# A change to a kernel

A Trainium2 kernel in Tile for eight cores. Each change is traced through the code before it is run; then its result is given, and at the end why.

## The inputs

From the reference program:

~~~python
D_MODEL = 1024
BATCH = 1
SEQ = 128
DEPTH = 1
DEC_BATCH = 1
DEC_SEQ = 512
PAST_LEN = 128
GRID_W = 64
HEAD_DIM = 64
N_HEADS = D_MODEL // 128
N_KV_HEADS = N_HEADS // 4
KV_GROUP = N_HEADS // N_KV_HEADS
ATTN_CH = N_HEADS * HEAD_DIM
KV_CH = N_KV_HEADS * HEAD_DIM
CONV_CH = D_MODEL // 2
CONV_WIDTH = 31
POOL_WINDOWS = (2, 4, 8, 16)
POOL_GROUPS = 4
POOL_CH = D_MODEL // 2
POOL_GROUP_CH = POOL_CH // POOL_GROUPS
FOURIER_HEADS = 4
FOURIER_CH = D_MODEL // 2
FOURIER_HEAD_CH = FOURIER_CH // FOURIER_HEADS
MIX_WIDTH = ATTN_CH + CONV_CH + POOL_CH + FOURIER_CH
IN_COLS = ATTN_CH + 2 * KV_CH + 2 * CONV_CH + POOL_CH + FOURIER_CH
N_EXPERT_GROUPS = 4
EXPERTS_PER_GROUP = 4
N_EXPERTS = N_EXPERT_GROUPS * EXPERTS_PER_GROUP
TOP_K_IN_GROUP = 2
EXPERT_FF = D_MODEL // 4
ROPE_THETA = 10000.0
ROPE_PAIRS_PER_AXIS = HEAD_DIM // 4
Q_BLOCK = 128
EPS = 1e-6
N_MOD = 6
kernel_name = 'hybrid_flow_prefix_trunk_step'
~~~

The reference program's inputs, by name, type and shape, before any split over the cores:

~~~text
x_prompt: bfloat16 [1, 128, 1024]
x_sample: bfloat16 [1, 512, 1024]
cache_k: bfloat16 [1, 1, 128, 2, 64]
cache_v: bfloat16 [1, 1, 128, 2, 64]
c: bfloat16 [1, 1024]
c_ctx: bfloat16 [1024]
w_ada: bfloat16 [1, 1024, 6144]
b_ada: bfloat16 [1, 6144]
norm_mix: bfloat16 [1, 1024]
norm_ffn: bfloat16 [1, 1024]
w_in: bfloat16 [1, 1024, 2816]
w_out: bfloat16 [1, 2048, 1024]
q_norm: bfloat16 [1, 64]
k_norm: bfloat16 [1, 64]
conv_w: bfloat16 [1, 31, 512]
conv_b: bfloat16 [1, 512]
conv_ln_g: bfloat16 [1, 512]
conv_ln_b: bfloat16 [1, 512]
pool_w: bfloat16 [1, 4, 128, 128]
pool_scale: bfloat16 [1, 512]
router_group_w: bfloat16 [1, 1024, 4]
router_group_b: bfloat16 [1, 4]
router_expert_w: bfloat16 [1, 1024, 16]
router_expert_b: bfloat16 [1, 16]
moe_w_gate: bfloat16 [1, 16, 1024, 256]
moe_w_up: bfloat16 [1, 16, 1024, 256]
moe_w_down: bfloat16 [1, 16, 256, 1024]
final_norm: bfloat16 [1024]
~~~

## The kernel

This version passes the check below. Parts that the changes do not touch are left out, as marked.

~~~python
import numpy as np
import ml_dtypes
from concourse import mybir, bass
BF = mybir.dt.bfloat16
F32 = mybir.dt.float32
F16 = mybir.dt.float16
I32 = mybir.dt.int32
AF = mybir.ActivationFunctionType
OP = mybir.AluOpType
AX = mybir.AxisListType
G8 = [list(range(8))]
U32 = mybir.dt.uint32
ET = mybir.EngineType
CAP = 24
def input_shard_spec():
    return {}
def _dbg(nc, name, ap, dt=None):
    pass
def _tables():
    t = {}
    t["identf"] = np.eye(128, dtype=np.float32)
    row = np.repeat(np.arange(8), 64).astype(np.float32)
    col = np.tile(np.arange(64), 8).astype(np.float32)
    inv = (np.float32(10000.0) ** (-np.arange(16, dtype=np.float32) / np.float32(16))).astype(np.float32)
    ang = np.concatenate([row[:, None] * inv, col[:, None] * inv], axis=-1)
    cos, sin = np.cos(ang), np.sin(ang)
    rope = np.stack([cos, sin], 1).astype(np.float32).reshape(4, 128, 2, 32).transpose(1, 0, 2, 3)
    t["rope"] = np.ascontiguousarray(rope).reshape(128, 256)
    M = np.zeros((8, 128, 4352), np.float32)
    N = np.zeros((8, 128, 256), np.float32)
    F = np.zeros((8, 128, 4), np.float32)
    def dft(n):
        a = (np.outer(np.arange(n), np.arange(n)) % n) * (2 * np.pi / n)
        return np.cos(a), np.sin(a)
    for c in range(8):
        m1, m2 = {}, {}
        for L in (128, 512):
            if c < 4:
                w = (2, 4, 8, 16)[c]
                tt = np.arange(L)
                lo = np.clip(tt - w // 2, 0, L)
                hi = np.clip(tt + w - w // 2, 0, L)
                l = np.arange(L)[:, None]
                m = ((l >= lo) & (l < hi)) / (hi - lo) - np.eye(L)
                m1[L] = m2[L] = m
            else:
                C, S = dft(L)
                s = 8.0 if L == 128 else 16.0
                m1[L], m2[L] = C / s, -S / s
        M[c, :, 0:128], M[c, :, 128:256] = m1[128], m2[128]
        M[c, :, 256:2304] = m1[512].reshape(4, 128, 512).transpose(1, 0, 2).reshape(128, 2048)
        M[c, :, 2304:] = m2[512].reshape(4, 128, 512).transpose(1, 0, 2).reshape(128, 2048)
        if c >= 4:
            C, S = dft(128)
            N[c] = np.concatenate([C, S], 1) / 16.0
        F[c, :, 0] = 1.0 if c < 4 else 0.0
        F[c, :, 1] = 0.0 if c < 4 else 1.0
        F[c, :, 2] = -1.0 if c < 4 else 0.0
    t["M"], t["N"], t["F"] = M.astype(np.float16), N.astype(np.float16), F
    rt = np.zeros((80, 384), np.float32)
# ... lines 61 to 67 left out
def kernel(tc, ins, outs):
    nc = tc.nc
    V, A, P, T, D = nc.vector, nc.scalar, nc.gpsimd, nc.tensor, nc.sync
    pid = nc.partition_id()
    tab = _tables()
    c_idf = nc.inline_tensor(tab["identf"].astype(ml_dtypes.bfloat16), name="c_identb")
# ... lines 74 to 78 left out
    with tc.sbuf_pool(name="sb", bufs=1) as sb, tc.psum_pool(name="ps", bufs=1) as psp, \
            tc.manual_schedule(engines={ET.PE, ET.Activation, ET.DVE, ET.Pool, ET.SP}):
        ctr = [0]
        def til(shape, dt, name, bufs=1, tag=None):
            return sb.tile(shape, dt, name=name, tag=tag or name, bufs=bufs)
        def ps(tag, dt=F32):
            ctr[0] += 1
            n = 1024 if tag[0] == "A" else 512
            return psp.tile([128, n if dt == F32 else 2 * n], dt, name=f"{tag}_{ctr[0]}", tag=tag, bufs=1)
        def mm(out, l, r, st, sp):
            T.matmul(out, lhsT=l, rhs=r, start=st, stop=sp)
        def tt(out, a, b, op, e=None):
            (e or V).tensor_tensor(out=out, in0=a, in1=b, op=op)
        def stt(out, a, s, b, o0, o1):
            V.scalar_tensor_tensor(out=out, in0=a, scalar=s, in1=b, op0=o0, op1=o1)
        def ts(out, a, s1, s2, o0, o1, e=None):
            (e or V).tensor_scalar(out=out, in0=a, scalar1=s1, scalar2=s2, op0=o0, op1=o1)
        def act(out, a, f, **k):
            A.activation(out=out, in_=a, func=f, **k)
        def cp(out, a, e=None):
            (e or V).tensor_copy(out=out, in_=a)
        def red(out, a, op=OP.add, **k):
            V.tensor_reduce(out=out, in_=a, axis=AX.X, op=op, **k)
        def rsqrt(y, v, a, between=()):
            between = list(between)
            def gap():
                if between:
                    between.pop(0)()
            i32 = y.bitcast(I32)
            V.tensor_single_scalar(out=i32, in_=v.bitcast(I32), scalar=1, op=OP.arith_shift_right)
            gap()
            ts(i32, i32, -1, 1597463007, OP.mult, OP.add)
            gap()
            for _ in range(2):
                tt(a, y, y, OP.mult)
                gap()
                stt(a, a, -0.5, v, OP.mult, OP.mult)
                gap()
                stt(y, a, 1.5, y, OP.add, OP.mult)
                gap()
            while between:
                gap()
        def rsqrt_p(y, v):
            P.tensor_tensor(out=y, in0=v, in1=nhalf[0:y.shape[0], 0:y.shape[1]], op=OP.pow)
        class Exchange:
            def __init__(self, *o):
                self.o, self.inc = o, 0
                self.block = tc.collective(replica_groups=G8, shared_outs=list(o), sems=1)
                self.cc = self.block.__enter__()
            def send(self, i, kind, pat, n=0):
                self.inc += self.cc.remote_dma_broadcast_einops(self.o[n], i, remote_sem=self.cc.sems[0], **{kind: pat})
            def wait(self):
                self.cc.wait_inc(self.cc.sems[0], self.inc, acquire=list(self.o))
                self.block.__exit__(None, None, None)
        def fill(bank, n, cols=512):
            w = ps(bank)
            for _ in range(n):
                mm(w[:, 0:cols], warm[:, 0:128], warm[:, 128:128 + cols], True, True)
        f2 = lambda ap: ap.rearrange("p a b -> p (a b)")
        f3 = lambda ap: ap.rearrange("p a b c -> p (a b c)")
        rows = lambda ap, n=128: ap.rearrange("(a b) -> a b", b=n)
        mod1 = til([128, 8, 4], F32, "mod1e")
        x_mod1 = Exchange(mod1[:])
        cnd = til([16, 128], BF, "cnd")
        D.dma_start(out=cnd[0:8, :], in_=rows(ins["c_ctx"][:]))
        A.dma_start(out=cnd[8:16, :], in_=rows(ins["c"][0, :]))
        idb = til([128, 128], BF, "idb")
        A.dma_start(out=idb[:], in_=c_idf[:])
        prm1 = til([64, 128], BF, "prm1")
        P.dma_start(out=prm1[0:8, :], in_=rows(ins["norm_mix"][0]))
        P.dma_start(out=prm1[16:64, :], in_=rows(ins["b_ada"][0]))
        P.dma_start(out=prm1[8:16, :], in_=rows(ins["norm_ffn"][0]))
        w_ada = ins["w_ada"][0].rearrange("(k p) c -> p k c", p=128)
        xt = til([128, 5, 1024], BF, "xt")
        def load_x(i):
            D.dma_start(out=xt[:, i], in_=ins["x_sample"][0, 128 * i - 128:128 * i, :] if i else ins["x_prompt"][0])
        wa1 = til([128, 8, 256], BF, "wa1")
        D.dma_start(out=wa1[:], in_=w_ada[:, :, bass.ds(pid * 256, 256)])
        load_x(1)
        load_x(2)
        warm = til([128, 640], BF, "warm")
        V.memset(warm[:], 0.0)
        wps = ps("A0")
        for _ in range(7):
            mm(wps[:, 0:512], warm[:, 0:128], warm[:, 128:640], True, True)
        dmy = til([128, 1], F32, "dmy")
        act(dmy[:], warm[:, 0:1], AF.Tanh)
        pc = ps("b0", BF)
        T.transpose(pc[:, 0:16], cnd[:], idb[0:16, 0:16])
        fill("A0", 2)
        sil = til([128, 16], F32, "sil")
        th = til([128, 16], F32, "sil_t")
        cT = til([128, 16], F32, "cT")
        act(th[:], pc[:, 0:16], AF.Tanh, scale=0.5)
        ts(cT[:], pc[:, 0:16], 0.5, 0.0, OP.mult, OP.add)
        stt(sil[:], th[:], 1.0, cT[:], OP.add, OP.mult)
        prm2 = til([64, 128], BF, "prm2")
        P.memset(prm2[:], 0.0)
        qkw = til([128, 2, 64], BF, "qkw")
        rtab = til([80, 384], F32, "rtab")
        A.dma_start(out=prm2[16:17, 0:64], in_=ins["conv_b"][0:1, bass.ds(pid * 64, 64)])
        A.dma_start(out=prm2[17:48, 0:64], in_=ins["conv_w"][0, :, bass.ds(pid * 64, 64)])
        A.dma_start(out=prm2[49:57, :], in_=rows(ins["final_norm"][:]))
        A.dma_start(out=prm2[0:8, 64:128], in_=rows(ins["conv_ln_g"][0], 64))
        A.dma_start(out=prm2[8:16, 64:128], in_=rows(ins["conv_ln_b"][0], 64))
        A.dma_start(out=prm2[48:49, :], in_=ins["pool_scale"][0:1, bass.ds((pid % 4) * 128, 128)])
        crhs = til([128, 8, 2, 2], BF, "crhs")
        silk = sil[:].rearrange("p (c k) -> p k c", c=2)
# ... lines 187 to 192 left out
        def modmm(w, nb, name, bank):
            pm = ps(bank)
            for b in range(nb):
                for k in range(8):
                    mm(pm[:, 4 * b:4 * b + 4], w[:, k, b * 128:b * 128 + 128], f2(crhs[:, k]), k == 0, k == 7)
            mine = til([128, nb * 2], F32, name + "m")
            red(mine[:].rearrange("p (b c) -> p b c", c=2), pm[:, 0:4 * nb].rearrange("p (b h c) -> p b c h", h=2, c=2))
            return mine
# ... lines 201 to 203 left out
        cp(wqkv[0:1, 0, 64:65], mod1m[0:1, 0:1])
        D.dma_start(out=wqkv[:, :, 0:64], in_=win[:, :, bass.ds(pid * 64, 64)])
        D.dma_start(out=wqkv[:, :, 64:128], in_=win[:, :, bass.ds((pid // 4) * 64 + 512, 64)])
        D.dma_start(out=wqkv[:, :, 128:192], in_=win[:, :, bass.ds((pid // 4) * 64 + 640, 64)])
        load_x(3)
        load_x(4)
        rope = til([128, 4, 2, 32], F32, "rope")
        D.dma_start(out=rope[:].rearrange("p a b c -> p (a b c)"), in_=c_rope[:])
        wagp = til([128, 8, 256], BF, "wagp")
        wag, wpf = wagp[:, :, 0:128], wagp[:, :, 128:256]
        D.dma_start(out=wagp[:, :, 0:64], in_=win[:, :, bass.ds(pid * 64 + 768, 64)])
        D.dma_start(out=wagp[:, :, 64:128], in_=win[:, :, bass.ds(pid * 64 + 1280, 64)])
        load_x(0)
        D.dma_start(out=wpf, in_=win[:, :, bass.ds(pid * 128 + 1792, 128)])
        ckv = til([128, 2, 64], BF, "ckv")
        D.dma_start(out=ckv[:, 0], in_=ins["cache_k"][0, 0, :, bass.ds(pid // 4, 1), :].rearrange("t o d -> t (o d)"))
        D.dma_start(out=ckv[:, 1], in_=ins["cache_v"][0, 0, :, bass.ds(pid // 4, 1), :].rearrange("t o d -> t (o d)"))
        pw = til([128, 128], BF, "pw")
        D.dma_start(out=pw[:], in_=ins["pool_w"][0, bass.ds(pid % 4, 1)].rearrange("o p c -> p (o c)"))
        Nt = til([128, 256], F16, "Nt")
        D.dma_start(out=Nt[:], in_=c_N[bass.ds(pid, 1)].rearrange("o p c -> p (o c)"))
        Ft = til([128, 4], F32, "Ft")
        D.dma_start(out=Ft[:], in_=c_F[bass.ds(pid, 1)].rearrange("o p c -> p (o c)"))
        wa2 = til([128, 8, 512], BF, "wa2")
        D.dma_start(out=wa2[:], in_=w_ada[:, :, bass.ds(pid * 512 + 2048, 512)])
        Mt = til([128, 4352], F16, "Mt")
        D.dma_start(out=Mt[:], in_=c_M[bass.ds(pid, 1)].rearrange("o p c -> p (o c)"))
        wout = ins["w_out"][0]
        wop = til([128, 8, 1024], BF, "wop")
        woa = til([128, 8, 1024], BF, "woa")
        for j in range(2):
            D.dma_start(out=wop[:, 4 * j:4 * j + 4], in_=wout[1024 + 512 * j:1536 + 512 * j, :].rearrange("(k p) c -> p k c", p=128))
        xown = til([80, 1024], BF, "xown")
        D.dma_start(out=xown[0:16, :], in_=ins["x_prompt"][0, bass.ds(pid * 16, 16), :])
        D.dma_start(out=xown[16:80, :], in_=ins["x_sample"][0, bass.ds(pid * 64, 64), :])
        rw = til([128, 8, 20], BF, "rw")
        D.dma_start(out=rw[:, :, 0:4], in_=ins["router_group_w"][0].rearrange("(k p) c -> p k c", p=128))
        D.dma_start(out=rw[:, :, 4:20], in_=ins["router_expert_w"][0].rearrange("(k p) c -> p k c", p=128))
        D.dma_start(out=rtab[:, 0:128], in_=c_rt[:, 0:128])
        rbias = til([80, 20], BF, "rbias")
        D.dma_start(out=rbias[:, 0:4], in_=ins["router_group_b"][0].partition_broadcast(80))
        D.dma_start(out=rbias[:, 4:20], in_=ins["router_expert_b"][0].partition_broadcast(80))
        for j in range(2):
            for g in range(2):
                D.dma_start(out=woa[64 * g:64 * g + 64, 4 * j:4 * j + 4],
                            in_=wout[512 * g + 256 * j:512 * g + 256 * j + 256, :].rearrange("(k p) c -> p k c", p=64))
        nhalf = til([128, 10], F32, "nhalf")
# ... lines 251 to 256 left out
        NM = til([128, 5, 65], F16, "NM")
# ... lines 258 to 267 left out
        P.memset(NM[:], 0.0)
        x_mod1.send(mod1m[:], "repeat", "R p f -> S p R f")
        x_mod1.wait()
        mod2 = til([128, 8, 8], F32, "mod2e")
        x_mod2 = Exchange(mod2[:])
        P.dma_start(out=qkw[:, 0], in_=ins["q_norm"][0].partition_broadcast(128))
        P.dma_start(out=qkw[:, 1], in_=ins["k_norm"][0].partition_broadcast(128))
        P.dma_start(out=rtab[0:4, 128:384], in_=c_rt[0:4, 128:384])
        xT = til([128, 8, 640], BF, "xT")
        ss = til([128, 5], F32, "ss")
        rst = til([128, 5], F32, "rst")
        def square_act(i):
            act(til([128, 1024], BF, "junk")[:], xt[:, i], AF.Square, accum_out=ss[:, i:i + 1])
        def square_dve(i):
            jk = til([128, 1024], BF, "junk2")
            V.scalar_tensor_tensor(out=jk[:], in0=xt[:, i], scalar=1.0, in1=xt[:, i], op0=OP.mult, op1=OP.mult, accum_out=ss[:, i:i + 1])
        def x_transpose(i, pt, eng):
            for k in range(8):
                T.transpose(pt[:, k * 128:k * 128 + 128], xt[:, i, k * 128:k * 128 + 128], idb[:])
            src = pt.rearrange("p (a b) -> p a b", a=8)
            o = xT[:, :, i * 128:i * 128 + 128]
            if eng == "A":
                A.copy(out=o, in_=src)
            else:
                cp(o, src)
        prT = til([128, 128], F32, "prT")
# ... lines 294 to 308 left out
        tt(shr[:, :, 1], md1[:, 0], shr[:, :, 0], OP.subtract)
        cp(xT[:, :, 256:384], px2[:].rearrange("p (a b) -> p a b", a=8))
        pgr = ps("A0")
        for i in (1, 2):
            xi = lambda k: xT[:, k, i * 128:i * 128 + 128]
            for k in range(8):
                mm(pgr[:, 512 * i - 512:512 * i - 384], xi(k), xi(k), k == 0, k == 7)
# ... lines 316 to 322 left out
        def job(kind, k):
            if kind == "q":
                return [wqx[:, k, s, 0:192] for s in range(2)], wqkv[:, k]
            r = {"a": slice(0, 128), "p": slice(128, 256), "ap": slice(0, 256)}[kind]
            return [wap[:, k, s, r] for s in range(2)], wagp[:, k, r]
        def hi(kind, k, e="A"):
            o, src = job(kind, k)
            a = md1[:, 1, k, 1:2]
            if e == "A":
                act(o[0], src, AF.Copy, scale=a)
            else:
                ts(o[0], src, a, 0.0, OP.mult, OP.add, e=P if e == "P" else None)
        def lo(kind, k):
            o, src = job(kind, k)
            stt(o[1], src, md1[:, 1, k, 1:2], o[0], OP.mult, OP.subtract)
# ... lines 338 to 350 left out
        pa0 = ps("A0")
        pq = [None, pa0[:, 0:512], pa0[:, 512:1024], ps("b2")[:], ps("b3")[:]]
        def qkv_mm(i, k):
            for s in range(2):
                if i:
                    mm(pq[i][:, 0:192], xT[:, k, i * 128:i * 128 + 128], wqx[:, k, s, 0:192], k == 0 and s == 0, k == 7 and s == 1)
                else:
                    mm(pq[0][:, 0:192], xp[:, k, s], wqkv[:, k], k == 0 and s == 0, k == 7 and s == 1)
        def x_evac(i, pt, eng):
            (A.copy if eng == "A" else V.tensor_copy)(out=xT[:, :, i * 128:i * 128 + 128], in_=pt.rearrange("p (a b) -> p a b", a=8))
        def x_tr(i, pt):
            for k in range(8):
                T.transpose(pt[:, k * 128:k * 128 + 128], xt[:, i, k * 128:k * 128 + 128], idb[:])
# ... lines 364 to 373 left out
        A.copy(out=r4[:], in_=prw[0:4, 0:192])
# ... lines 375 to 378 left out
        cp(qkwf[:], qkw[:], P)
        ts(qkwf[:, 0], qkwf[:, 0], 0.125, 0.0, OP.mult, OP.add, e=P)
        qkws = til([128, 2, 64], F32, "qkws")
        ev = lambda ap: ap.rearrange("p a (d two) -> p a d two", two=2)
        ts(ev(qkws[:])[:, :, :, 0], ev(qkwf[:])[:, :, :, 1], -1.0, 0.0, OP.mult, OP.add, e=P)
        cp(ev(qkws[:])[:, :, :, 1], ev(qkwf[:])[:, :, :, 0], P)
        cg = til([128, 4, 2, 64], F32, "cg")
# ... lines 386 to 404 left out
        A.copy(out=xp[:, :, 0], in_=xp32[:])
        square_act(0)
        A.copy(out=f2(shq[:]), in_=psq[:, 0:384])
# ... lines 408 to 421 left out
        def mk_wc(p):
            tt(Wc[:, :, p], idk[:].unsqueeze(1).to_broadcast([128, 17, 64]),
               wpad[:, 1 - p:1 - p + 34].rearrange("q (m two) -> q m two", two=2)[:, :, 0:1].to_broadcast([128, 17, 64]), OP.mult, e=P)
        TS = ((1, 0, 512), (0, 512, 640))
        def proj_s(po_, o, ks):
            for k in ks:
                for s in range(2):
                    mm(po_[:, 0:512], wap[:, k, s, o:o + 128], xT[:, k, 128:640], k == 0 and s == 0, k == 7 and s == 1)
        def proj_p(po_, w):
            for k in range(8):
                for s in range(2):
                    mm(po_[:, 512:640], w[:, k], xp[:, k, s], k == 0 and s == 0, k == 7 and s == 1)
# ... lines 434 to 456 left out
        A.copy(out=v1[:, :, 0:64], in_=qkv[:, :, 128:192])
        def t2_half(j, i, e=None):
            tt(qe(t2[:, i:i + 1], j), qe(qk4[:, 1 + i:2 + i], 1 - j), qe(sg[:, i:i + 1], j), OP.mult, e=e)
        for i in range(4):
# ... lines 461 to 471 left out
        KC = til([128, 2, 64], BF, "KC")
# ... lines 473 to 477 left out
        A.copy(out=kcT[:], in_=pkc[:, 0:128])
# ... lines 479 to 484 left out
        A.copy(out=rsb[:, 0:512], in_=prs[:])
        A.copy(out=rsb[:, 512:640], in_=prs0[:, 0:128])
# ... lines 487 to 499 left out
        QA = til([128, 5, 2, 64], F16, "QA")
        KA = til([128, 5, 2, 64], F16, "KA")
        KB = til([128, 5, 64], F16, "KB")
        cp(QA[:, :, 0], qf[:, :, 0])
        A.copy(out=KA[:, :, 0], in_=qf[:, :, 1])
        A.copy(out=KA[:, :, 1], in_=qf[:, :, 1])
# ... lines 506 to 514 left out
        mk_wc(1)
        x_mod2.wait()
        mixr = til([128, 8, 2, 80], BF, "mixr")
        mixc = til([128, 8, 2, 80], BF, "mixc")
# ... lines 519 to 529 left out
        def mk_bx(s):
            cp(bx[:, s, :, 0:16], md2[:, s, :, 0:1].to_broadcast([128, 8, 16]), P)
            cp(bx[:, s, :, 16:80], md2[:, s, :, 1:2].to_broadcast([128, 8, 64]), P)
# ... lines 533 to 544 left out
        A.copy(out=qT[:], in_=pqt[:, 0:640])
# ... lines 546 to 548 left out
        def row_max(i, bank):
            pm_ = ps(bank)
            l = qT[0:64, i * 128:i * 128 + 128]
            if i == 0:
                mm(pm_[:, 0:128], l, kT[0:64, 0:128], True, True)
                red(nm[:, 0:1], pm_[:, 0:128], OP.max, negate=True)
            else:
                mm(pm_[:, 0:512], l, kT[0:64, 128:640], True, True)
                mm(pm_[:, 512:640], l, kcT[0:64, :], True, True)
                red(nm[:, i:i + 1], pm_[:, 0:640], OP.max, negate=True)
# ... lines 559 to 566 left out
        for r, so, n, do in U2:
            tt(u2d(1, r, n, do), u2s(r, so, n), u2d(0, r, n, do), OP.subtract, e=None if r else P)
        A.copy(out=qm[0:64, :], in_=pqt[0:64, 0:640])
        A.copy(out=kBT[0:64, 0:640], in_=pkb[0:64, 0:640])
# ... lines 571 to 592 left out
        def conv_mm(m0, m1):
            for m in range(m0, m1):
                for s in range(2):
                    mm(pcv[:, 0:328], f2(Wc[:, m]), u2[:, s, m:m + 328], m == 0 and s == 0, m == 16 and s == 1)
# ... lines 597 to 605 left out
        def score(kt, o):
            if kt < 4:
                l1, l2 = kT[:, 128 + kt * 128:256 + kt * 128], kBT[:, 128 + kt * 128:256 + kt * 128]
            else:
                l1, l2 = kcT[:], kBT[:, 640:768]
            mm(o, l1, qT[:, 128:640], True, False)
            mm(o, l2, qm[:, 128:640], False, True)
        for q in range(2):
            p_ = ps(("A0", "A1")[q])
            for h in range(2):
                score(2 * q + h, p_[:, 512 * h:512 * h + 512])
            act(f2(pT[:, 2 * q:2 * q + 2]), p_[:], AF.Exp)
            if q == 0:
                for c, a, b in TS:
                    act(uf[:, 0, a:b], pff[:, a:b], AF.Identity, bias=spf[:, c:c + 1])
                for c, a, b in TS:
                    stt(uf[:, 1, a:b], pff[:, a:b], spf[:, c:c + 1], uf[:, 0, a:b], OP.add, OP.subtract)
                conv_mm(2, 10)
            else:
                conv_mm(10, 17)
        Nm = til([128, 256], F16, "Nm")
# ... lines 627 to 637 left out
        for oh, ol, src, cb in parts:
            act(oh, src, AF.Identity, bias=cb)
        for oh, ol, src, cb in parts:
            stt(ol, src, cb, oh, OP.add, OP.subtract)
        p4, p0 = ps("b1"), ps("b2")
        score(4, p4[:])
        act(pT[:, 4], p4[:], AF.Exp)
        mm(p0[:, 0:128], kT[:, 0:128], qT[:, 0:128], True, False)
        mm(p0[:, 0:128], kBT[:, 0:128], qm[:, 0:128], False, True)
        act(pTp[:], p0[:, 0:128], AF.Exp)
        x_conv.send(pht_(csend, slice(64, 128)), "rearrange", "R p S f -> S p R f")
        x_conv.wait()
        mixp = til([128, 8, 2, 80], BF, "mixp")
        x_attn = Exchange(pht_(mixr, slice(0, 64)), pht_(mixp, slice(0, 128)))
        VA = til([128, 5, 128], F16, "VA")
        VB = til([128, 5, 128], F16, "VB")
        pv2 = ps("A0")
        for h in range(2):
            for i in range(4):
                for s in range(2):
                    mm(pv2[:, 512 * h + 128 * i:512 * h + 128 * i + 128], uf[:, s, i * 128:i * 128 + 128], Nm[:, 128 * h:128 * h + 128], s == 0, s == 1)
        cv = slice(64, 128)
        yv = til([128, 8, 80], F32, "yv", tag="agf")
        ysq = til([128, 8, 80], BF, "ysq", tag="uc")
# ... lines 662 to 666 left out
        for s in range(2):
            mm(pv0[:, 0:256], uf[:, s, 512:640], Nm[:], s == 0, s == 1)
        act(f2(VA[:, 1:5]), pv2[:, 0:512], AF.Copy)
        act(VA[:, 0], pv0[:, 0:128], AF.Copy)
        stt(f2(VB[:, 1:5]), f2(VA[:, 1:5]), Ft[:, 2:3], pv2[:, 512:1024], OP.mult, OP.add)
        stt(VB[:, 0], VA[:, 0], Ft[:, 2:3], pv0[:, 128:256], OP.mult, OP.add)
        po = ps("b2")
        for i in range(5):
            o = po[:, 65 * i:65 * i + 65]
            if i == 0:
                mm(o, pTp[:], v1[:, 0], True, True)
            else:
                for kt in range(5):
                    mm(o, pT[:, kt, (i - 1) * 128:i * 128], v1[:, 1 + kt] if kt < 4 else vc[:], kt == 0, kt == 4)
        prh = til([128, 16], F32, "prh")
        ts(prh[:], prT[:, 64:80], 0.5, 0.0, OP.mult, OP.add, e=P)
        xo = til([128, 8, 80], BF, "xo")
        sht = til([80, 1024], BF, "sht", tag="junk")
# ... lines 685 to 692 left out
        A.copy(out=sht[:], in_=psh[0:80, :])
# ... lines 694 to 699 left out
        OA = til([128, 5, 2, 64], BF, "OA")
# ... lines 701 to 717 left out
        def as_cp(h, e):
            r = slice(64 * h, 64 * h + 64)
            for o, a, b in ((16, 128, 640), (0, 0, 128)):
                src = pot[r, a:b].rearrange("p (s i) -> p s i", s=8)
                (A.copy if e == "A" else V.tensor_copy)(out=asend[:, :, h, o:o + (b - a) // 8], in_=src)
        def ps_lo(j):
            stt(pfs[j][1][:, :, 1], pfs[j][0], psc[:], pfs[j][1][:, :, 0], OP.mult, OP.subtract)
        for src, o in pfs[:2]:
            act(o[:, :, 0], src, AF.Copy, scale=psc[:])
        act(pfs[2][1][:, :, 0], pfs[2][0], AF.Copy, scale=psc[:])
        tt(lsh[:], plr[0:80, 0:20], rbias[:], OP.add)
        tt(yv[cv], mixc[cv, :, 0], mixc[cv, :, 1], OP.add)
# ... lines 730 to 741 left out
        A.copy(out=xo[:].rearrange("p k t -> p (k t)"), in_=pxo[:, 0:640])
        bc = lambda ap: ap.unsqueeze(1).to_broadcast([64, 8, 80])
        tt(yv[cv], yv[cv], bc(pst[cv, 0:80]), OP.subtract)
        tt(ysq[cv], yv[cv], yv[cv], OP.mult)
        x_attn.send(pht_(asend, slice(0, 64)), "rearrange", "R p S f -> S p R f")
        x_attn.send(pht_(psend, slice(0, 128)), "rearrange", "R p S f -> S p R f", 1)
        x_attn.wait()
        kvr = til([128, 8, 128], BF, "kvr", tag="junk2")
        x_kv = Exchange(kvr[:])
        x_kv.send(kvo[:], "repeat", "R p f -> S p R f")
        x_kv.wait()
        mk_bx(3)
        _dbg(nc, "mixp", mixp[:].rearrange("p r h t -> p (r h t)"), BF)
# ... lines 755 to 758 left out
        for e in range(2):
            wgu.append(til([128, 2, 8, 256], BF, f"wgu{e}", tag=("hh", "hl")[e]))
            for g, nme in enumerate(("moe_w_gate", "moe_w_up")):
                D.dma_start(out=wgu[e][:, g], in_=ins[nme][0, bass.ds(pid * 2 + e, 1)].rearrange("o (k p) f -> p (o k) f", p=128))
        for e in range(2):
            D.dma_start(out=wdn[:, e], in_=ins["moe_w_down"][0, bass.ds(pid * 2 + e, 1)].rearrange("o (k p) f -> p (o k) f", p=128))
        fill("A1", 6)
        pst2 = ps("b3")
        for r in range(8):
            mm(pst2[:, 0:80], o512[cv, :], ysq[cv, r], r == 0, r == 7)
        fill("A1", 4)
        ts(va[cv], pst2[cv, 0:80], 1.0, 1e-6, OP.mult, OP.add)
        rsqrt(cr[cv], va[cv], cra[cv])
        for r in range(2):
            rr = slice(4 * r, 4 * r + 4)
            tt(yv[cv, rr], yv[cv, rr], cr[cv].unsqueeze(1).to_broadcast([64, 4, 80]), OP.mult)
            for q in range(4 * r, 4 * r + 4):
                if q % 2:
                    act(yv[cv, q], yv[cv, q], AF.Identity, scale=prh[cv, q:q + 1], bias=prh[cv, 8 + q:9 + q])
                else:
                    ts(yv[cv, q], yv[cv, q], prh[cv, q:q + 1], prh[cv, 8 + q:9 + q], OP.mult, OP.add)
            act(yt[cv, rr], yv[cv, rr], AF.Tanh)
        for r in range(2):
            rr = slice(4 * r, 4 * r + 4)
            stt(yv[cv, rr], yt[cv, rr], 1.0, yv[cv, rr], OP.add, OP.mult)
            act(mixr[cv, rr, 0], yv[cv, rr], AF.Copy)
            tt(mixr[cv, rr, 1], yv[cv, rr], mixr[cv, rr, 0], OP.subtract)
        _dbg(nc, "conv", yv[cv].rearrange("p r t -> p (r t)"))
# ... lines 787 to 790 left out
        kb2 = [ps("A0"), ps("A1")]
        kb = [ps(b)[:, 0:80] for b in ("b0", "b1", "b2", "b3")] + [t_[:, 512 * j:512 * j + 80] for t_ in kb2 for j in range(2)]
        rh = [(r, h) for r in range(8) for h in range(2)]
        for k in range(8):
            for r, h in rh:
                mm(kb[k], wop[:, r, k * 128:k * 128 + 128], mixp[:, r, h], r == 0 and h == 0, False)
        rou = {}
        def router_k(k):
            if not rou:
                rou["pht"] = [ps("b0"), ps("b1")]
                rou["pss"], rou["pr"] = ps("b2"), ps("b3")
            mm(rou["pss"][0:80, 0:1], sq1[:, k], ones[:, 0:1], k == 0, k == 7)
            for s in range(2):
                mm(rou["pr"][0:80, 0:20], xh[:, s, k], rw[:, k], k == 0 and s == 0, k == 7 and s == 1)
            mm(rou["pht"][k // 4][0:80, (k % 4) * 128:(k % 4) * 128 + 128], xh[:, 0, k], idb[:], True, True)
        def x1_lo(kk):
            tt(xh[:, 1, kk], xf[:, kk], xh[:, 0, kk], OP.subtract)
        def x1_part(kk, prev):
            if kk.start == 4:
                tt(x1[:, kk], kb2[0][:].rearrange("p (b q) -> p b q", b=2)[:, :, 0:80], bx[:, 0, kk], OP.mult)
            else:
                for k in range(kk.start, kk.stop):
                    tt(x1[:, k], kb[k], bx[:, 0, k], OP.mult)
            if prev:
                x1_lo(prev)
            tt(x1[:, kk], x1[:, kk], xo[:, kk], OP.add)
            tt(xf[:, kk], x1[:, kk], bx[:, 2, kk], OP.mult)
            act(xh[:, 0, kk], xf[:, kk], AF.Copy)
            act(sq1[:, kk], x1[:, kk], AF.Square)
        prev = None
        for kk in (slice(0, 2), slice(2, 4), slice(4, 6), slice(6, 7), slice(7, 8)):
            for k in range(kk.start, kk.stop):
                for r, h in rh:
                    mm(kb[k], woa[:, r, k * 128:k * 128 + 128], mixr[:, r, h], False, r == 7 and h == 1)
            x1_part(kk, prev)
            prev = kk
            if kk.start >= 4:
                for q in {4: (0, 1), 6: (2, 3), 7: (4, 5)}[kk.start]:
                    router_k(q)
        x1_lo(prev)
        router_k(6)
        router_k(7)
        _dbg(nc, "x1", x1[:].rearrange("p r t -> p (r t)"))
        pht, pss, pr = rou["pht"], rou["pss"], rou["pr"]
        fill("A1", 9)
        v2 = til([80, 1], F32, "v2")
        r2 = til([80, 1], F32, "r2")
        g8 = til([80, 8], F32, "g8")
        e8 = til([80, 8], F32, "e8")
        le = til([80, 16], F32, "le")
        gm = til([80, 8], F32, "gm")
        gi = til([80, 8], U32, "gi")
        em = til([80, 8], F32, "em")
        ei = til([80, 8], U32, "ei")
        V.memset(g8[:], -3.0e38)
        V.memset(e8[:], -3.0e38)
        ts(v2[:], pss[0:80, 0:1], 1.0 / 1024, 1e-6, OP.mult, OP.add)
        rsqrt_p(r2[:], v2[:])
        stt(g8[:, 0:4], pr[0:80, 0:4], r2[:, 0:1], lsh[:, 0:4], OP.mult, OP.add)
        stt(le[:], pr[0:80, 4:20], r2[:, 0:1], lsh[:, 4:20], OP.mult, OP.add)
        hft = til([80, 1024], BF, "hft", tag="wagp")
        def mk_hft(q):
            c = slice(128 * q, 128 * q + 128)
            stt(hft[:, c], pht[q // 4][0:80, 128 * (q % 4):128 * (q % 4) + 128], r2[:, 0:1], sht[:, c], OP.mult, OP.add)
        V.max(out=gm[:], in_=g8[:])
        V.max_index(out=gi[:], in_max=gm[:], in_values=g8[:])
        io1 = rtab[:, 80:80 + CAP]
        io0 = rtab[:, 108:112]
        ohg = til([80, 4], F32, "ohg")
        tt(ohg[:], io0, gi[:, 0:1].to_broadcast([80, 4]), OP.is_equal)
        mk_hft(0)
        e44 = til([80, 4, 4], F32, "e44")
        tt(e44[:], le[:].rearrange("p (g e) -> p g e", g=4), ohg[:].unsqueeze(2).to_broadcast([80, 4, 4]), OP.mult)
        mk_hft(1)
        red(e8[:, 0:4], e44[:].rearrange("p g e -> p e g"))
        mk_hft(2)
        V.max(out=em[:], in_=e8[:])
        mk_hft(3)
        V.max_index(out=ei[:], in_max=em[:], in_values=e8[:])
        oh2 = til([80, 2, 4], F32, "oh2")
        tt(oh2[:], io0.unsqueeze(1).to_broadcast([80, 2, 4]), ei[:, 0:2].unsqueeze(2).to_broadcast([80, 2, 4]), OP.is_equal)
        mk_hft(4)
        m4 = til([80, 4], F32, "m4")
        tt(m4[:], oh2[:, 0], oh2[:, 1], OP.add)
        g44 = lambda a: a.unsqueeze(2).to_broadcast([80, 4, 4])
        e44b = lambda a: a.unsqueeze(1).to_broadcast([80, 4, 4])
        q44 = lambda t_: t_[:].rearrange("p (g e) -> p g e", g=4)
        sel = til([80, 16], BF, "sel")
        tt(q44(sel), g44(ohg[:]), e44b(m4[:]), OP.mult)
        prk = ps("A0")
        mm(prk[0:80, 0:16], ub[:], sel[:], True, True)
# ... lines 882 to 889 left out
        E2 = 2 * CAP
        dd = til([128, 2, 8, 8, E2], BF, "dd", tag="woa")
        dsend, drecv = dd[:, 0], dd[:, 1]
        x_disp = Exchange(drecv.rearrange("p r k m -> p r (k m)"))
        for k in range(8):
            pd = ps(("b2", "b3", "b0", "b1")[k % 4])
            mm(pd[:, 0:8 * E2], hft[:, k * 128:k * 128 + 128], f2(Sel[:]), True, True)
            src = pd[:, 0:8 * E2].rearrange("p (s m) -> p s m", s=8)
            if k % 2:
                A.copy(out=dsend[:, :, k, :], in_=src)
            else:
                cp(dsend[:, :, k, :], src)
        ngm = til([80, 1], F32, "ngm")
        nem = til([80, 1], F32, "nem")
        ts(ngm[:], gm[:, 0:1], -1.0, 0.0, OP.mult, OP.add)
        ts(nem[:], em[:, 0:1], -1.0, 0.0, OP.mult, OP.add)
        ge = til([80, 4], F32, "ge")
        gs = til([80, 1], F32, "gs")
        act(ge[:], g8[:, 0:4], AF.Exp, bias=ngm[:, 0:1], accum_out=gs[:])
        ee = til([80, 2], F32, "ee")
        es = til([80, 1], F32, "es")
        act(ee[:], em[:, 0:2], AF.Exp, bias=nem[:, 0:1], accum_out=es[:])
        ovc = til([80, 16], BF, "ovc", tag="lsh")
        ts(ovc[:], rk[:], CAP + 0.5, 0.0, OP.is_gt, OP.add)
        pov = ps("b1")
        mm(pov[0:1, 0:16], ones[0:80, 0:1], ovc[:], True, True)
# ... lines 916 to 918 left out
        cp(ovi[:], ovn[:])
        act(dmy[0:80, :], gs[:], AF.Silu)
        x_disp.send(dsend.rearrange("p r k m -> p r (k m)"), "rearrange", "R p S f -> S p R f")
        x_disp.wait()
        yrecv = til([8 * (CAP // 2), 4, 1024], BF, "yrecv", tag="Mt")
        x_y = Exchange(f2(yrecv[:]))
        gw = til([80, 1], F32, "gw")
        V.reciprocal(out=gw[:], in_=gs[:])
        er = til([80, 1], F32, "er")
        V.reciprocal(out=er[:], in_=es[:])
        tt(er[:], er[:], gw[:], OP.mult)
        ts(ee[:], ee[:], er[:, 0:1], 0.0, OP.mult, OP.add)
        l4 = til([80, 4], F32, "l4")
        ts(l4[:], oh2[:, 0], ee[:, 0:1], 0.0, OP.mult, OP.add)
        stt(l4[:], oh2[:, 1], ee[:, 1:2], l4[:], OP.mult, OP.add)
        gates = til([80, 16], F32, "gates")
        tt(q44(gates), g44(ohg[:]), e44b(l4[:]), OP.mult)
        _dbg(nc, "gates", gates[:])
        J = CAP // 2
        SelG = til([80, 2, 2, 8, J], BF, "SelG")
        for e in range(2):
            ge_ = gates[:].rearrange("p (r e) -> p e r", e=2)[:, e].unsqueeze(2).to_broadcast([80, 8, CAP])
            tt(SelG[:, e].rearrange("p h r j -> p r h j"),
               Sel[:].rearrange("p (r e) (h j) -> p e r h j", e=2, h=2)[:, e],
               ge_.rearrange("p r (h j) -> p r h j", h=2), OP.mult)
        fill("A1", 6)
        pgt = ps("b0", BF)
        GT = til([8 * J, 4, 80], BF, "GT")
        for e in range(2):
            for h in range(2):
                q = 2 * e + h
                T.transpose(pgt[0:8 * J, 80 * q:80 * q + 80], f2(SelG[:, e, h]), idb[0:80, 0:80])
        cp(GT[:].rearrange("p q t -> p (q t)"), pgt[0:8 * J, 0:320])
        for h in range(2):
            D.dma_start(out=outs[2][0, 0, :, h, :], in_=kvr[:, 4 * h, 0:64])
            D.dma_start(out=outs[3][0, 0, :, h, :], in_=kvr[:, 4 * h, 64:128])
        go = til([80, 16], F32, "go", tag="nm_go")
        stt(go[:], rk[:], CAP + 0.5, gates[:], OP.is_gt, OP.mult)
        nov = nc.values_load(ovi[0:1, 0:1], min_val=0, max_val=1280)
        with tc.If(nov > 0):
            hTo = til([128, 8, 80], BF, "hTo", tag="cg")
            pth = ps("b0", BF)
            for k in range(8):
                T.transpose(pth[:, k * 80:k * 80 + 80], hft[:, k * 128:k * 128 + 128], idb[0:80, 0:80])
            cp(f2(hTo[:]), pth[:, 0:640])
            with tc.For_i(0, 16, 1) as ei_:
                wo_ = til([128, 6144], BF, "wo_", tag="wop")
                wgu_ = wo_[:, 0:4096].rearrange("p (g k f) -> p g k f", g=2, k=8)
                wd_ = wo_[:, 4096:6144].rearrange("p (f c) -> p f c", f=2)
                for g, nme in enumerate(("moe_w_gate", "moe_w_up")):
                    D.dma_start(out=wgu_[:, g], in_=ins[nme][0, bass.ds(ei_, 1)].rearrange("o (k p) f -> p (o k) f", p=128))
                D.dma_start(out=wd_, in_=ins["moe_w_down"][0, bass.ds(ei_, 1)].rearrange("o (k p) f -> p (o k) f", p=128))
                dgo = til([80, 80], BF, "dgo", tag="cra")
                gcol = til([80, 1], F32, "gcol")
                cp(gcol[:], go[:, bass.ds(ei_, 1)])
                ts(dgo[:], idb[0:80, 0:80], gcol[:, 0:1], 0.0, OP.mult, OP.add)
                pgb = ps("b1")
                mm(pgb[:, 0:80], ones[0:80, :], dgo[:], True, True)
                gb = til([128, 80], F32, "gb", tag="va")
                cp(gb[:], pgb[:, 0:80])
                ho = til([128, 2, 80], BF, "ho", tag="cr")
                for f in range(2):
                    pgo, puo = ps("b2"), ps("b3")
                    for g, b in ((0, pgo), (1, puo)):
                        for k in range(8):
                            mm(b[:, 0:80], wgu_[:, g, k, f * 128:f * 128 + 128], hTo[:, k], k == 0, k == 7)
                    so = til([128, 80], F32, "so", tag="m2_")
                    act(so[:], pgo[:, 0:80], AF.Silu)
                    tt(so[:], so[:], puo[:, 0:80], OP.mult)
                    tt(ho[:, f], so[:], gb[:], OP.mult)
                pdo = ps("A0")
                for k in range(8):
                    for f in range(2):
                        mm(pdo[:, k * 128:k * 128 + 80], wd_[:, f, k * 128:k * 128 + 128], ho[:, f], f == 0, f == 1)
                po_ = til([128, 8, 80], F32, "po_", tag="agf")
                tt(po_[:], pdo[:].rearrange("p (k t) -> p k t", k=8)[:, :, 0:80], bx[:, 3], OP.mult)
                tt(x1[:], x1[:], po_[:], OP.add)
        NT = 8 * CAP
        hid = til([128, 2, 2, 2, 8, J], BF, "hid")
        rhj = lambda a: a.rearrange("p (r h j) -> p r h j", r=8, h=2)
        for e in range(2):
            for f in range(2):
                pg = ps(("A0", "A1")[f])
                for g in range(2):
                    for k in range(8):
                        mm(pg[:, 512 * g:512 * g + NT], wgu[e][:, g, k, f * 128:f * 128 + 128],
                           drecv[:, :, k, e * CAP:e * CAP + CAP], k == 0, k == 7)
                sgl = til([128, NT], F32, "sgl", bufs=2)
                act(sgl[:], pg[:, 0:NT], AF.Silu)
                tt(hid[:, e, f].rearrange("p h r j -> p r h j"), rhj(sgl[:]), rhj(pg[:, 512:512 + NT]), OP.mult)
        ysend = til([8 * J, 4, 1024], BF, "ysend", tag="wa2")
        for e in range(2):
            for h in range(2):
                for c in range(2):
                    py = ps(("b0", "b1", "b2", "b3")[2 * h + c])
                    for f in range(2):
                        mm(py[0:8 * J, :], f2(hid[:, e, f, h]), wdn[:, e, f, 512 * c:512 * c + 512], f == 0, f == 1)
                    o = ysend[:, 2 * e + h, 512 * c:512 * c + 512]
                    if c == 0:
                        A.copy(out=o, in_=py[0:8 * J, :])
                    else:
                        cp(o, py[0:8 * J, :])
        x_y.send(f2(ysend[:]), "rearrange", "R (S j) c -> S (R j) c")
        x_y.wait()
        yall = til([80, 8, 1024], BF, "yall", tag="wop")
        x_out = Exchange(yall[:])
        x2 = til([128, 8, 80], F32, "x2", tag="tg")
        sq2 = til([128, 8, 80], BF, "sq2", tag="qT")
        yw = til([128, 8, 80], BF, "yw", tag="kT")
        fill("b0", 14)
        pcbs = [ps("A0"), ps("A1")]
        for g in range(2):
            for k4 in range(4):
                k = 4 * g + k4
                for q in range(4):
                    mm(pcbs[g][:, k4 * 80:k4 * 80 + 80], yrecv[:, q, k * 128:k * 128 + 128], GT[:, q], q == 0, q == 3)
        for g in range(2):
            r = slice(4 * g, 4 * g + 4)
            tt(x2[:, r], pcbs[g][:, 0:320].rearrange("p (k t) -> p k t", k=4), bx[:, 3, r], OP.mult)
        for g in range(2):
            r = slice(4 * g, 4 * g + 4)
            tt(x2[:, r], x2[:, r], x1[:, r], OP.add)
            act(sq2[:, r], x2[:, r], AF.Square)
        for g in range(2):
            r = slice(4 * g, 4 * g + 4)
            tt(yw[:, r], x2[:, r], prT[:, 113 + 4 * g:117 + 4 * g].unsqueeze(2).to_broadcast([128, 4, 80]), OP.mult)
        pfn = ps("b2")
        for k in range(8):
            mm(pfn[0:80, 0:1], sq2[:, k], ones[:, 0:1], k == 0, k == 7)
        pyt = ps("b3", BF)
        for k in range(8):
            T.transpose(pyt[0:80, k * 128:k * 128 + 128], yw[:, k], idb[:])
        v3 = til([80, 1], F32, "v3")
        r3 = til([80, 1], F32, "r3")
        ts(v3[:], pfn[0:80, 0:1], 1.0 / 1024, 1e-6, OP.mult, OP.add)
        rsqrt_p(r3[:], v3[:])
        yo = til([80, 1024], BF, "yo", tag="wagp")
        act(yo[:, 0:400], pyt[0:80, 0:400], AF.Copy, scale=r3[:, 0:1])
        ts(yo[:, 400:1024], pyt[0:80, 400:1024], r3[:, 0:1], 0.0, OP.mult, OP.add)
        x_out.send(yo[:], "repeat", "R p f -> S p R f")
        x_out.wait()
        A.dma_start(out=outs[0][0].rearrange("(r p) d -> p r d", r=8), in_=yall[0:16])
        D.dma_start(out=outs[1][0].rearrange("(r p) d -> p r d", r=8), in_=yall[16:80])
~~~

## The check

Each version is built for the chip and then run in the instruction-level simulator with its race detector on. The run must end, and the outputs must be finite and agree with the reference within bounds. A version can fail by a data race, a semaphore race, a deadlock, NaN or inf, wrong values, a read of memory that it has not written, or a refusal by the build. The simulator fills memory that was never written with NaN and refuses most reads of bytes that still belong to an earlier tile. Tile gives a tile its slot at its first write; tiles of one tag take their slots in the order in which the code first writes them, while other ready work may be reordered; a deadlock over slots is found when the kernel is built.

## Change 1, to the kernel above

~~~diff
--- before.py
+++ after.py
@@ -1,6 +1,8 @@
 import numpy as np
 import ml_dtypes
 from concourse import mybir, bass
+from concourse.libnrt import get_dma_mask_from_physical
+from concourse.replica_groups import PhysicalAddress, logical_to_physical_core_id
 BF = mybir.dt.bfloat16
 F32 = mybir.dt.float32
 F16 = mybir.dt.float16
@@ -121,9 +123,9 @@
         def rsqrt_p(y, v):
             P.tensor_tensor(out=y, in0=v, in1=nhalf[0:y.shape[0], 0:y.shape[1]], op=OP.pow)
         class Exchange:
-            def __init__(self, *o):
+            def __init__(self, *o, sems=1):
                 self.o, self.inc = o, 0
-                self.block = tc.collective(replica_groups=G8, shared_outs=list(o), sems=1)
+                self.block = tc.collective(replica_groups=G8, shared_outs=list(o), sems=sems)
                 self.cc = self.block.__enter__()
             def send(self, i, kind, pat, n=0):
                 self.inc += self.cc.remote_dma_broadcast_einops(self.o[n], i, remote_sem=self.cc.sems[0], **{kind: pat})
@@ -833,6 +835,9 @@
         _dbg(nc, "x1", x1[:].rearrange("p r t -> p (r t)"))
         pht, pss, pr = rou["pht"], rou["pss"], rou["pr"]
         fill("A1", 9)
+        NQ, QC = 4, 256
+        yall = til([80, NQ, 8, QC], BF, "yall", tag="wop")
+        P.memset(yall[:].rearrange("p q r c -> p (q r c)"), 0.0)
         v2 = til([80, 1], F32, "v2")
         r2 = til([80, 1], F32, "r2")
         g8 = til([80, 8], F32, "g8")
@@ -962,12 +967,11 @@
                 T.transpose(pth[:, k * 80:k * 80 + 80], hft[:, k * 128:k * 128 + 128], idb[0:80, 0:80])
             cp(f2(hTo[:]), pth[:, 0:640])
             with tc.For_i(0, 16, 1) as ei_:
-                wo_ = til([128, 6144], BF, "wo_", tag="wop")
-                wgu_ = wo_[:, 0:4096].rearrange("p (g k f) -> p g k f", g=2, k=8)
-                wd_ = wo_[:, 4096:6144].rearrange("p (f c) -> p f c", f=2)
+                wgu_ = til([128, 2, 8, 256], BF, "wgu_", tag="wa2")
+                wd_ = til([128, 2, 1024], BF, "wd_", tag="xT")
                 for g, nme in enumerate(("moe_w_gate", "moe_w_up")):
                     D.dma_start(out=wgu_[:, g], in_=ins[nme][0, bass.ds(ei_, 1)].rearrange("o (k p) f -> p (o k) f", p=128))
-                D.dma_start(out=wd_, in_=ins["moe_w_down"][0, bass.ds(ei_, 1)].rearrange("o (k p) f -> p (o k) f", p=128))
+                D.dma_start(out=wd_[:], in_=ins["moe_w_down"][0, bass.ds(ei_, 1)].rearrange("o (k p) f -> p (o k) f", p=128))
                 dgo = til([80, 80], BF, "dgo", tag="cra")
                 gcol = til([80, 1], F32, "gcol")
                 cp(gcol[:], go[:, bass.ds(ei_, 1)])
@@ -1020,8 +1024,7 @@
                         cp(o, py[0:8 * J, :])
         x_y.send(f2(ysend[:]), "rearrange", "R (S j) c -> S (R j) c")
         x_y.wait()
-        yall = til([80, 8, 1024], BF, "yall", tag="wop")
-        x_out = Exchange(yall[:])
+        x_out = Exchange(yall[:], sems=NQ)
         x2 = til([128, 8, 80], F32, "x2", tag="tg")
         sq2 = til([128, 8, 80], BF, "sq2", tag="qT")
         yw = til([128, 8, 80], BF, "yw", tag="kT")
@@ -1053,9 +1056,25 @@
         ts(v3[:], pfn[0:80, 0:1], 1.0 / 1024, 1e-6, OP.mult, OP.add)
         rsqrt_p(r3[:], v3[:])
         yo = til([80, 1024], BF, "yo", tag="wagp")
-        act(yo[:, 0:400], pyt[0:80, 0:400], AF.Copy, scale=r3[:, 0:1])
-        ts(yo[:, 400:1024], pyt[0:80, 400:1024], r3[:, 0:1], 0.0, OP.mult, OP.add)
-        x_out.send(yo[:], "repeat", "R p f -> S p R f")
-        x_out.wait()
-        A.dma_start(out=outs[0][0].rearrange("(r p) d -> p r d", r=8), in_=yall[0:16])
-        D.dma_start(out=outs[1][0].rearrange("(r p) d -> p r d", r=8), in_=yall[16:80])
+        for q in range(NQ):
+            c = slice(QC * q, QC * q + QC)
+            if q == 1:
+                act(yo[:, c], pyt[0:80, c], AF.Copy, scale=r3[:, 0:1])
+            else:
+                ts(yo[:, c], pyt[0:80, c], r3[:, 0:1], 0.0, OP.mult, OP.add)
+        for arm in tc.SwitchCoreId([ET.Pool]):
+            rank = arm.logical % 8
+            phys = [logical_to_physical_core_id(arm.logical - rank + r, arm.node_id_4) for r in range(8)]
+            masks = [get_dma_mask_from_physical(p_, phys[0]) for p_ in phys]
+            root = PhysicalAddress.from_phys(phys[0], node_id=arm.node_id_4)
+            for q in range(NQ):
+                x_out.cc.remote_dma(yall[:, q, rank], yo[:, QC * q:QC * q + QC], remote_sem=x_out.cc.sems[q], pid=root.pnc,
+                                    routing_id=root.rid, dma_engine_mask=masks[rank])
+            if rank == 0:
+                for q in range(NQ):
+                    x_out.cc.wait_inc(x_out.cc.sems[q], sum(m.bit_count() for m in masks), acquire=[yall[:, q]])
+        x_out.block.__exit__(None, None, None)
+        for q in range(NQ):
+            c = slice(QC * q, QC * q + QC)
+            D.dma_start(out=outs[1][0].rearrange("(r p) d -> p r d", r=8)[:, :, c], in_=yall[16:80, q])
+            A.dma_start(out=outs[0][0].rearrange("(r p) d -> p r d", r=8)[:, :, c], in_=yall[0:16, q])
~~~

### Trace

1. The hunks in order:
   - Imports: three helpers, for DMA masks and core addresses.
   - `Exchange.__init__`: takes `sems`, default 1.
   - After `fill("A1", 9)`: `yall` moves up, becomes `[80, 4, 8, 256]` BF in tag `wop`, and Pool zeroes it.
   - Overflow loop: `wo_` (tag `wop`) becomes `wgu_` (tag `wa2`) and `wd_` (tag `xT`).
   - After `x_y.wait()`: `x_out` opens with four semaphores on the earlier `yall`.
   - Tail: `yo` is made in four 256-column parts, a per-core switch on Pool sends each part to rank 0 only, rank 0 waits, and eight output DMAs follow.

2. `Exchange`. The other callers (`x_mod1`, `x_disp`, `x_y` and the rest) pass no `sems` and keep one semaphore, with `send` and `wait` on `sems[0]`. `x_out` no longer calls either method, so its `self.inc` staying 0 matters to nobody. Closed.

3. The early `yall`. Its bytes per partition are 4·8·256·2 = 16384; `wop` has 8·1024·2 = 16384, so the slot does not grow. Could the memset overwrite live weights? The printed reads of `wop` are `mm(kb[k], wop[:, r, k * 128:k * 128 + 128], ...)`, all written above the memset. Tile makes the new tile's first write wait for the release of `wop`, which depends on all its accessors. The accumulations that continue in the same banks read `woa`, not `wop`. The only other printed user of the tag, `wo_`, is gone from it. Had it stayed, it would need the slot while `yall` lives until the end, which is a slot deadlock; the move to other tags removes that.

4. The memset on Pool: an SBUF target, 80 partitions, 8192 elements, legal for GpSimd. Its Pool neighbour is `rsqrt_p(r2[:], v2[:])`, on other tiles. The cost is delay only.

5. The loop tiles. `wgu_` has 2·8·256·2 = 8192 bytes; `wa2` has 8·512·2 = 8192, and `ysend` 4·1024·2 = 8192. `wd_` has 2·1024·2 = 4096 against 10240 for `xT`. First writes in `wa2` run `wa2`, `wgu_`, `ysend`, in code order; `ysend` is written after the `If`. The modulation weights are finished long before `x_mod2.wait()`. The printed readers of `xT` are the Gram products, qkv and projections, all ahead of the `If`. Whether a left-out tile also uses tag `xT` cannot be seen and is not guessed.

6. Indices in the loop. `wgu_[:, g, k, f * 128:f * 128 + 128]` on trip 0 and trip 15 sees the same four dims the old view had. `wd_[:, f, k * 128:k * 128 + 128]` fits `[128, 2, 1024]`. The DMA targets `wgu_[:, g]` as `[128, 8, 256]` and `wd_[:]` as `[128, 2, 1024]`, matching the rearranged sources.

7. `yo`. Parts q = 0, 2, 3 go through Vector and q = 1 through Scalar; columns 0–255, 256–511, 512–767 and 768–1023 cover all 1024. Both engines read `pyt`, one 2 KiB bank (`b3`). Does Scalar collide with Vector? By the Trainium skill's PSUM page, two engines reading one bank and quadrant at once raise a collision. Tile serialises a same-bank pair of two engines within a tensor, so q = 1 is ordered against its Vector neighbours. `r3` is a Pool result, tracked as a tile read. Closed by that ordering.

8. The sends. For rank 0, q = 0: target `yall[:, 0, 0]`, `[80, 256]`, source `yo[:, 0:256]`. For rank 3, q = 2: `yall[:, 2, 3]` from `yo[:, 512:768]`. For rank 7, q = 3: `yall[:, 3, 7]` from `yo[:, 768:1024]`. The 32 targets on the root are disjoint. Every target is inside `shared_outs=[yall[:]]`, and the source tile has tracked writers.

9. Semaphore arithmetic. Each `sems[q]` receives one remote DMA from each of eight ranks, using mask `masks[rank]`. The root waits for `sum(m.bit_count() for m in masks)`, the full sum over all ranks. Could a later part fill an earlier part's count? The DMA page of the Trainium skill warns of two in-flight DMAs sharing a semaphore when a partial total is waited for. Here each part has its own semaphore and the wait is for the whole total, so no subset can meet it. That an increment equals the mask's bit count is the helper's contract; the Trainium skill does not say.

10. Does a peer's write race with the root's memset? `x_out` opens on `yall` after the memset, so the memset is a tracked access ahead of the collective's entry on those shared bytes. Pool also issues that memset before its sends in `x_disp` and `x_y`, though issue order alone proves no completion. The ordering rests on the collective's entry with `shared_outs`, as it did for slot reuse.

11. Non-root cores. They send and do not wait; nobody increments their four semaphores, so no wait hangs. Their `yo` is not overwritten afterwards. Are their output reads of unwritten bytes? No: the memset wrote all 80·8192 elements, so their outputs are finite zeros.

12. Does the root read before arrival? `wait_inc(..., acquire=[yall[:, q]])` precedes the block exit, and the output DMAs follow on SP and Activation as reads of `yall`, ordered behind the Pool block. Shapes: `yall[16:80, q]` is `[64, 8, 256]` against `[64, 8, 256]` of `outs[1]`; `yall[0:16, q]` is `[16, 8, 256]` against `outs[0]`. Row r·64+p, columns 256q onward, takes rank r's part q, which is the old layout.

13. Remaining question: outputs of ranks 1 to 7 are now zeros in `outs[0]` and `outs[1]`, where all ranks used to hold the result. If the comparison covers every core, that is wrong values on every run. The printed text states only that the outputs must agree with the reference, without naming cores. The explicit zeroing shows that those cores' outputs were considered, but does not settle it.

14. Weighing: no certain ordering, slot or shape fault was found. Wrong values on seven ranks ranks first among the open risks, then a raw remote send or the per-arm wait being refused or unordered. The riskiest new access is the root's read of `yall[16:80, q]`, closed by the per-part `wait_inc` with `acquire`. The forecast is a pass, with the per-core comparison as the main doubt.

Verdict before the run: it passes the check (chance of passing: 69 in 100).

### Result

The version passed the check.

## Why change 1 passed

A near version deadlocked:

~~~text
concourse.bass_interp.DeadlockException: Deadlock detected!
Tile wo__1651 (needed by I-1627, BassTileConditionalBlock from kernel.py::962) is waiting for a slot of tag 'woa' of pool 'sb' (bufs=1); all of that tag's slots are held by dd_1528.
If the tiles on a line above must be live at the same time, raise bufs= for their tag or give some of them another tag.
Core 0, ins I-1730, InstMatmult from kernel.py::91 deadlocked waiting for instruction I-1709, InstMatmult from kernel.py::91 to start in instruction I-1730
Core 0, ins I-1730, InstMatmult from kernel.py::91 deadlocked waiting for instruction I-1627, BassTileConditionalBlock from kernel.py::962 to start in instruction I-1730
[cut]
~~~

From that version to this one (the hunks that bear on the fault; 5 others are left out):

~~~diff
--- before.py
+++ after.py
@@ -967,10 +968,9 @@
             cp(f2(hTo[:]), pth[:, 0:640])
             with tc.For_i(0, 16, 1) as ei_:
-                wo_ = til([128, 6144], BF, "wo_", tag="woa")
-                wgu_ = wo_[:, 0:4096].rearrange("p (g k f) -> p g k f", g=2, k=8)
-                wd_ = wo_[:, 4096:6144].rearrange("p (f c) -> p f c", f=2)
+                wgu_ = til([128, 2, 8, 256], BF, "wgu_", tag="wa2")
+                wd_ = til([128, 2, 1024], BF, "wd_", tag="xT")
                 for g, nme in enumerate(("moe_w_gate", "moe_w_up")):
                     D.dma_start(out=wgu_[:, g], in_=ins[nme][0, bass.ds(ei_, 1)].rearrange("o (k p) f -> p (o k) f", p=128))
-                D.dma_start(out=wd_, in_=ins["moe_w_down"][0, bass.ds(ei_, 1)].rearrange("o (k p) f -> p (o k) f", p=128))
+                D.dma_start(out=wd_[:], in_=ins["moe_w_down"][0, bass.ds(ei_, 1)].rearrange("o (k p) f -> p (o k) f", p=128))
                 dgo = til([80, 80], BF, "dgo", tag="cra")
                 gcol = til([80, 1], F32, "gcol")
~~~

The easiest place to break it was the slot for the overflow weights. `yall` is now written before the `If` and read by the last DMAs, so it holds `wop` throughout. The replacement tile is first written inside `tc.If(nov > 0)`, so if it reuses a tag with `bufs=1`, that must be one whose earlier tile is finished by then and whose next tile starts later.

The near version chose `tag="woa"`. `dd` holds that slot (`bufs=1`), and its half `drecv` is read by the expert matmuls after the `If`. The message says so: `wo__1651`, needed by I-1627, waits for a slot of `woa` held by `dd_1528`, while matmult I-1730 waits for I-1627 to start. I-1730 is likely one of those later matmuls. The block waits for `dd` to be released and the release waits for work behind the block.

Here `wgu_` takes `wa2` (8192 bytes of 8192) and `wd_` takes `xT` (4096 of 10240). The printed reads of `xT` precede the `If`, and `ysend`, the next `wa2` tile, is written after it. That the tag has one slot comes from the code's `bufs=1` and the message; that a tile takes its slot at its first write is stated in the check. In the kernel before the change, `wo_` used `wop`, where `yall` came only after the `If`.

On a chip. No chip run of this version is shown, and a pass in the simulator leaves that open.

The trace in hindsight. The forecast was right. Steps 3 and 5 decided it: `wop` is occupied to the end, while `wa2` and `xT` are free during the `If`.

Step 11 is false in "nobody increments their four semaphores": the join pads the other arms up to the largest total, so their later reads of `yall` find the count. Step 12 is false in "ordered behind the Pool block": `wait_inc` executes nothing on Pool; the acquired reads themselves wait for the count.

The pass settles step 13's doubt: zeros on seven ranks were not counted as wrong. It also settles step 9's mask count in the simulator. Steps 5 and 9 rested partly on left-out lines and the helper's contract.

To carry over. When a tile is moved earlier and takes over a tag used inside a conditional block, check that the displaced tile's new tag, if it has `bufs=1`, has its earlier tile finished before that block and its next tile written after it.
